# A change to a kernel

A Trainium2 kernel in raw Bass for eight cores. Each change is traced through the code before it is run; then its result is given, and at the end why.

## The inputs

From the reference program:

~~~python
D_MODEL = 2048
BATCH = 8
SEQ = 2048
DEPTH = 1
DEC_BATCH = 16
DEC_SEQ = 32
PAST_LEN = 2048
CHUNK = 64
D_M = D_MODEL // 2
H_M = 4
DH_M = D_M // H_M
D_H = D_MODEL // 2
DH_H = 128
H_H = D_H // DH_H
CONV_W = 4
D_FF = 4 * D_MODEL
EPS = 1e-6
kernel_name = "hybrid_mlstm_hgrn2_streaming_step"
def setup_inputs(seed: int = 0) -> dict:
    key = jax.random.key(seed)
    ks = jax.random.split(key, 24)
    _, n_in = _split_points()
    nrm = jax.random.normal
    b_if = jnp.concatenate([
        0.1 * nrm(ks[7], (DEPTH, H_M)),
        jnp.broadcast_to(jnp.linspace(3.0, 6.0, H_M), (DEPTH, H_M)) + 0.1 * nrm(ks[8], (DEPTH, H_M)),
    ], axis=-1)
    return {
        "x_prompt": nrm(ks[0], (BATCH, SEQ, D_MODEL), jnp.float32),
        "x_sample": nrm(ks[1], (DEC_BATCH, DEC_SEQ, D_MODEL), jnp.float32),
        "cache_mlstm_conv": nrm(ks[2], (DEPTH, DEC_BATCH, CONV_W - 1, 2 * D_M), jnp.float32),
        "state_mlstm_C": 0.3 * nrm(ks[3], (DEPTH, DEC_BATCH, H_M, DH_M, DH_M), jnp.float32),
        "state_mlstm_n": 0.3 * nrm(ks[4], (DEPTH, DEC_BATCH, H_M, DH_M), jnp.float32),
        "state_mlstm_m": 0.5 * nrm(ks[5], (DEPTH, DEC_BATCH, H_M), jnp.float32),
        "state_hgrn_S": 0.3 * nrm(ks[6], (DEPTH, DEC_BATCH, H_H, DH_H, DH_H), jnp.float32),
        "g_mix": 1.0 + 0.02 * nrm(ks[9], (DEPTH, D_MODEL)),
        "w_in": nrm(ks[10], (DEPTH, D_MODEL, n_in)) * D_MODEL ** -0.5,
        "b_if": b_if,
        "w_conv": nrm(ks[11], (DEPTH, CONV_W, 2 * D_M)) * CONV_W ** -0.5,
        "b_conv": 0.02 * nrm(ks[12], (DEPTH, 2 * D_M)),
        "g_mnorm": 1.0 + 0.02 * nrm(ks[13], (DEPTH, H_M, DH_M)),
        "g_hnorm": 1.0 + 0.02 * nrm(ks[14], (DEPTH, D_H)),
        "hgrn_lb_logits": 0.5 * nrm(ks[15], (DEPTH + 1, D_H)),
        "w_branch_a": nrm(ks[16], (DEPTH, D_M, D_MODEL)) * D_M ** -0.5,
        "w_branch_b": nrm(ks[17], (DEPTH, D_H, D_MODEL)) * D_H ** -0.5,
        "w_out": nrm(ks[18], (DEPTH, D_MODEL, D_MODEL)) * D_MODEL ** -0.5,
        "g_ffn": 1.0 + 0.02 * nrm(ks[19], (DEPTH, D_MODEL)),
        "w_ff1": nrm(ks[20], (DEPTH, D_MODEL, D_FF)) * D_MODEL ** -0.5,
        "w_ff2": nrm(ks[21], (DEPTH, D_FF, D_MODEL)) * D_FF ** -0.5,
        "g_final": 1.0 + 0.02 * nrm(ks[22], (D_MODEL,)),
    }
~~~

## The kernel

This version passes the check below. Parts that the changes do not touch are left out, as marked.

~~~python
import numpy as np
from contextlib import ExitStack
import concourse.bass as bass
import concourse.mybir as mybir
from concourse.bass_utils import run_bass_kernel_spmd
F32 = mybir.dt.float32
BF16 = mybir.dt.bfloat16
AF = mybir.ActivationFunctionType
ALU = mybir.AluOpType
D = 2048
NCORE = 8
SEQ = 2048
EPS = 1e-6
C_QK, C_V, C_OM, C_IF, C_FH, C_IH, C_QH, C_GH, C_GA, C_GB = 0, 2048, 3072, 4096, 4104, 5128, 6152, 7176, 8200, 10248
NPART = 4
NHALF = 6
PAGE = 256
U_K, U_Q, U_V, U_QH, U_IH, U_FH, U_OM, U_GH, U_P3, U_OUT, U_FF = 0, 2, 4, 6, 8, 10, 12, 14, 16, 28, 32
CO_ID, CO_MNEG, CO_M01, CO_SEL, CO_BM = 0, 128, 256, 384, 896
CW = 900
PO_GMIX, PO_GFFN, PO_GHN, PO_GMN, PO_WCONV, PO_BCONV, PO_LBL, PO_BIF = 0, 16, 32, 40, 48, 112, 128, 144
PW = 146
class Tally:
    def __init__(self, sem, step, past):
        self.sem, self.step, self.n, self.past, self.here = sem, step, 0, past, {}
    def __call__(self, *name):
        self.n += self.step
        self.here[name] = self.n
        return self.sem, self.step
    def at(self, *name):
        if name in self.here:
            return self.sem, self.here[name]
        return self.sem, 1 if self.past is None else self.past[name]
    def also(self, *name):
        self.here[name] = self.n
    def last(self):
        return self.sem, self.n
class Queue:
    def __init__(self, engine):
        self.engine, self.seen = engine, {}
    def wait_ge(self, sem, value):
        if self.seen.get(sem, 0) < value:
            self.engine.wait_ge(sem, value)
            self.seen[sem] = value
class Buf:
    def __init__(self, tensor, nbytes):
        self.t, self.nbytes = tensor, nbytes
    def v(self, off, dt, *shape):
        return View(self, off, dt, shape)
class View:
    def __init__(self, buf, off, dt, shape):
        esz = 4 if dt == F32 else 2
        n = 1
        for s in shape:
            n *= s
        nb = n * esz
        assert off % 4 == 0 and off + nb <= buf.nbytes, (off, nb, buf.nbytes)
        a = buf.t[:, off // 4:(off + (nb + 3) // 4 * 4) // 4]
        if dt != F32:
            a = a.bitcast(dt)
        a = a[:, 0:n]
        self.flat = a
        if len(shape) == 2:
            a = a.rearrange("p (a b) -> p a b", a=shape[0])
        elif len(shape) == 3:
            a = a.rearrange("p (a b c) -> p a b c", a=shape[0], b=shape[1])
        self.ap, self.buf, self.off = a, buf, off
        self.blocked = len(shape) == 3 and nb == 16384
    def __getitem__(self, k):
        return self.ap[k]
UB = {"K": U_K, "Q": U_Q, "V": U_V, "QH": U_QH, "IH": U_IH, "FH": U_FH}
P12U = [("V", 0), ("K", 0), ("V", 1), ("K", 1), ("QH", 0), ("Q", 0), ("QH", 1), ("Q", 1), ("IH", 0), ("IH", 1), ("FH", 0), ("FH", 1)]
FILL = [(0, 5), (5, 9), (9, 12)]
class Tile:
    def __init__(self, t):
        self.id, self.p = t, t < 4
        self.LB, self.NB, self.n = (128, 4, 512) if self.p else (32, 2, 64)
        self.rows, self.blocks = (128, 4) if self.p else (64, 1)
        self.rh_ok = False
def schedule(tiles):
    steps, groups, order = [], [], []
    lanes = {"a": [], "n": []}
    bg = {"acc": 0.0, "last": "n"}
    count = {"conv": 0, "bank": 0, "p": 0, "s": 0}
    last = {}
    PT, ST = tiles[:4], tiles[4]
    def pull(only=None):
        names = [only] if only else (["n", "a"] if bg["last"] == "a" else ["a", "n"])
        waited = False
        for name in names:
            q = lanes[name]
            while q:
                try:
                    r = next(q[0])
                except StopIteration:
                    q.pop(0)
                    continue
                if r == "w":
                    waited = True
                    break
                bg["last"] = name
                return True
        return waited
    def tick(w=1.0):
        bg["acc"] += w
        while bg["acc"] >= 1.0:
            bg["acc"] -= 1.0
            if not pull():
                bg["acc"] = 0.0
    def drain(only=None):
        while pull(only):
            pass
    def take(ids):
        m = len(order)
        order.extend(ids)
        return [m + i for i in range(len(ids))]
    def group(m, evac):
        groups.append((m, evac))
        return len(groups) - 1
    def xbank():
        count["bank"] = (count["bank"] + 1) % 4
        return 4 + count["bank"]
    def norm_block(job):
        steps.append(("norm.scale", job))
        yield
        yield "w"
        yield "w"
        for half in range(2):
            steps.append(("norm.turn", job, half, xbank()))
            if half == 0:
                yield
        yield
    def norm1(T, xs, xns, blocks=None, gap=4, loaded=False):
        n = len(xs)
        if not loaded:
            for b in range(min(n, T.blocks)):
                steps.append(("x.load", T, xs[b % n], b, b % n))
        for _ in range(gap):
            yield "w"
        for b in range(T.blocks):
            job = ("n1", T, b, xs[b % n], xns[b % len(xns)], None if blocks is None else blocks[b % 2])
            g = norm_block(job)
            yield next(g)
            if b + n < T.blocks:
                steps.append(("x.load", T, xs[(b + n) % n], b + n, (b + n) % n))
            yield from g
            if blocks is not None:
                steps.append(("h.store.block", T, b, blocks[b % 2]))
            if b + n < T.blocks and n == 1:
                for _ in range(5):
                    yield "w"
        if T.p and blocks is None and T.id > 0:
            steps.append(("h.store", T))
    def norm2(T, b):
        yield from norm_block(("n2", T, b, None, None, None))
    def slot(T, kind, u, big=False):
        lane = "p" if T.p else "s"
        k = count[lane]
        if big:
            k += k % 2
        count[lane] = k + (2 if big else 1)
        names = [f"{lane}{(k + i) % 4}" for i in range(2 if big else 1)]
        before = [last[n] for n in names if n in last]
        for n in names:
            last[n] = (names[0], kind, T.id, u)
        return k % 4, names[0], before
    def p12(ctxs, lo, hi, place, pre=None, at=None):
        late = []
        cv = 0
        def flush():
            if late:
                steps.append(late.pop())
        for ui, (kind, u) in enumerate(P12U[lo:hi]):
            if at is not None and ui in at:
                at[ui]()
            (m,) = take([UB[kind] + u])
            ks = {T.id: slot(T, kind, u, kind == "FH" or kind in ("V", "IH") and not T.p) for T in ctxs}
            for j in range(4):
                for T in ctxs:
                    k = ks[T.id]
                    if kind == "QH":
                        steps.append(("qh", T, u, j, group(m, "act"), k))
                        flush()
                        if T.p:
                            tick(1.5)
                        if j == 3:
                            steps.append(("qh.store", T, u, k))
                    elif kind in ("K", "Q"):
                        cv += 1
                        c = count["conv"] = count["conv"] + 1
                        was = {}
                        for name, key in (("pad", (place, cv % 2)), ("acc", (place, cv % 3)), ("sg", (place, cv % 2))):
                            was[name] = last.get((name, key))
                            last[name, key] = c
                        steps.append(("conv", T, kind, u, j, group(m, "act"), c, cv, place, was))
                        flush()
                        late.append(("silu", T, kind, u, j, c, cv, place, was, k))
                        if T.p:
                            tick(0.5)
                    elif kind in ("V", "IH"):
                        if j >= T.blocks:
                            continue
                        if pre is not None and (kind, u) == P12U[0]:
                            pre(j)
                        steps.append(("tok", T, kind, u, j, group(m, "act"), k))
                        flush()
                        if T.p:
                            tick(1.5)
                        if j == T.blocks - 1:
                            steps.append(("tok.store", T, kind, u, k))
                    else:
                        steps.append(("fh", T, u, j, group(m, "act"), k))
                        flush()
                        if T.p:
                            tick(1.5)
                        if j == 3:
                            steps.append(("fh.store", T, u, k))
            if (kind, u) == ("Q", 1):
                flush()
                for T in ctxs:
                    k = slot(T, "G", 0) if T.p else (0, "", [])
                    for gi in range(2):
                        steps.append(("gate", T, gi, group(m, "act"), k))
                    steps.append(("gate.store", T, k))
                    if T is PT[0]:
                        lanes["a"].append(rec_p(T))
        flush()
    def p3(ctxs, hook):
        for i, (kind, u) in enumerate((("OM", 0), ("OM", 1), ("GH", 0), ("GH", 1))):
            (m,) = take([U_OM + i])
            hook(i)
            for j in range(4):
                for T in ctxs:
                    steps.append(("out.gate", T, kind, u, j, group(m, "act" if kind == "OM" else "dve")))
                    if T.p:
                        tick()
        for q in range(4):
            for gi in range(2):
                (m,) = take([U_P3 + 3 * q + gi])
                hook(4 + 3 * q + gi)
                for j in range(4):
                    for T in ctxs:
                        steps.append(("mix.gate", T, q, gi, j, group(m, "act")))
                        if T.p:
                            tick()
            (m,) = take([U_P3 + 3 * q + 2])
            for j in range(4):
                for T in ctxs:
                    ga = group(m, "dve")
                    steps.append(("branch", T, q, j, ga, group(m, "dve")))
                    if T.p:
                        tick()
    def tm_units(ctxs, ids, key, part, final, done=None, squares=False):
        def add(T, m, nb, b):
            steps.append(("add", T, key, part, nb, b, group(m, "dve"), squares))
        for nb in range(2 if final else 4):
            (m,) = take([ids[nb]])
            for T in ctxs:
                for b in range(T.blocks):
                    add(T, m, nb, b)
                    if T.p:
                        tick()
        if final:
            ms = take(ids[2:4])
            for T in ctxs:
                for b in range(T.blocks):
                    for nb in (2, 3):
                        add(T, ms[nb - 2], nb, b)
                        if T.p:
                            tick()
                    if done is not None:
                        done(T, b)
    def ff(ctxs, done, squares=False, mid=None):
        for part in range(NPART):
            if part == 1 and mid is not None:
                mid()
            base = U_FF + part * 8
            for i in range(4):
                (m,) = take([base + i])
                first = part == 0 and i == 0
                for T, j in [(T, j) for T in ctxs for j in range(4)] if first else [(T, j) for j in range(4) for T in ctxs]:
                    if not T.p and first and j == 0:
                        drain("n")
                    steps.append(("relu2", T, part, i, j, group(m, "act")))
                    if T.p:
                        tick()
            tm_units(ctxs, list(range(base + 4, base + 8)), "aT", part, part == NPART - 1, done, squares and part == NPART - 1)
    def final_norm(T, b, place):
        while lanes["a"]:
            yield "w"
        steps.append(("last.sum", T, b, place))
        yield
        steps.append(("last.scale", T, b, place, 0, 1))
        yield
    def final_now(T, b):
        steps.append(("last.sum", T, b, "end"))
        for i in range(2):
            steps.append(("last.scale", T, b, "end", i, 2))
    def rm_gates(T):
        for _ in range(4):
            yield "w"
        steps.append(("g.load", T))
        for _ in range(2):
            yield "w"
        if not T.p:
            for b in range(2):
                steps.append(("rm.load", T, b))
                steps.append(("rh.load", T, b))
        else:
            steps.append(("rm.load", T, 0))
        for _ in range(4):
            yield "w"
        for k in range(5):
            steps.append(("g", T, k))
            yield
        yield "w"
        steps.append(("g", T, 5))
        yield
    def rm_block(T, b):
        steps.append(("rm.score", T, b))
        yield
        yield "w"
        for hp in range(2):
            steps.append(("rm.num", T, b, hp))
            yield
        steps.append(("rm.den", T, b))
        yield
        steps.append(("rm.scale", T, b))
        for hp in range(2):
# ... lines 330 to 373 left out
    def rec_s(T):
        yield from rm_gates(T)
        for b in range(2):
            steps.append(("C.round", T, b))
            yield from rm_block(T, b)
            steps.append(("C.swap", T, b))
            steps.append(("S.round", T, b))
            yield from rh_block(T, b)
            steps.append(("S.swap", T, b))
        steps.append(("ends.s", T))
    def init_states():
        for k in range(8):
            steps.append(("zero", k))
            yield
    first = [norm_block(("n1", PT[0], b, ("x0", b), ("xn0", b % 3), None)) for b in range(4)]
    def pre0(b):
        for bb in ((0, 1, 2) if b == 0 else (b + 2,) if b < 2 else ()):
            next(first[bb])
        for bb in ((0, 1) if b == 0 else (b + 1,) if b < 3 else ()):
            for _ in first[bb]:
                pass
        if b == 3:
            steps.append(("setup",))
            lanes["a"].append(init_states())
# ... lines 398 to 406 left out
    def gains(place):
        steps.append(("gain", place))
        yield
    for t in range(4):
        T = PT[t]
        ctxs = [T] + ([ST] if t == 3 else [])
        def hook(i):
            if i == 2 and t > 0:
                drain("n")
            if i in (4, 7, 10, 13):
                steps.append(("x.in", T, (4, 7, 10, 13).index(i)))
            if i == 5 and t == 3:
                steps.append(("x.in", ST, 0))
            if i == 0 and t == 0:
                bl = [("hb", 0), ("hb", 1)]
                lanes["n"].append(norm1(PT[3], [("x3", 0), ("x3", 1)], [("xnB", 0)], bl, 0, True))
                lanes["n"].append(norm1(ST, [("x3", 0)], [("xnB", 0)], None, 6))
        p3(ctxs, hook)
        drain()
        if t < 3:
            steps.append(("h.load", PT[3], t))
        if t == 2:
            PT[3].rh_ok = False
            lanes["a"].append(rec_p(PT[3]))
            lanes["a"].append(rec_s(ST))
        tm_units(ctxs, list(range(28, 32)), "uT", 0, True, lambda T, b: lanes["n"].append(norm2(T, b)))
        if t < 3:
            p12([PT[3], ST], FILL[t][0], FILL[t][1], "B")
# ... lines 435 to 438 left out
        if t < 3:
            drain("n")
            lanes["a"].append(gains("mid"))
            ff(ctxs, lambda T, b: lanes["n"].append(final_norm(T, b, "mid")), False,
               (lambda: steps.append(("h.load", PT[t + 1], t))) if t < 2 else None)
            drain("a")
        else:
            while len(lanes["n"]) > 1:
                pull("n")
            steps.append(("gain", "end"))
            ff(ctxs, final_now, True)
    return steps, groups, order
def emit(past):
    nc = bass.Bass("TRN2", target_bir_lowering=False)
    es = ExitStack()
    dt_in = lambda name, shape: nc.dram_tensor(name, list(shape), F32, kind="ExternalInput").ap()
    dt_out = lambda name, shape: nc.dram_tensor(name, list(shape), F32, kind="ExternalOutput").ap()
# ... lines 456 to 480 left out
    def buf(name, nbytes):
        return Buf(es.enter_context(nc.sbuf_tensor(name, [128, nbytes // 4], F32)), nbytes)
    def sb(name, dt, *shape):
        n = 4 if dt == F32 else 2
        for s in shape:
            n *= s
        return buf(name, (n + 3) // 4 * 4).v(0, dt, *shape)
# ... lines 488 to 528 left out
    psb = [es.enter_context(nc.psum_tensor(f"psb{i}", [128, 512], F32)) for i in range(8)]
    PSF = lambda bank, off, n, parts=128: psb[bank][0:parts, off:off + n]
    PSB = lambda bank, off, n, parts=128: psb[bank][0:parts, :].bitcast(BF16)[:, off:off + n]
    tiles = [Tile(t) for t in range(5)]
    PT, ST = tiles[:4], tiles[4]
# ... lines 534 to 580 left out
    dram = lambda n, t, shape, dt: nc.dram_tensor(f"{n}{t}", list(shape), dt, kind="Internal").ap()
# ... lines 582 to 591 left out
    def new(name, step):
        tally[name] = Tally(es.enter_context(nc.semaphore(name)), step, past.get(name))
        return tally[name]
    pd, pr, pn = new("pe_dense", 1), new("pe_rec", 1), new("pe_norm", 1)
    ad, ar, an = new("act_dense", 1), new("act_rec", 1), new("act_norm", 1)
    vd, vr, vn = new("dve_dense", 1), new("dve_rec", 1), new("dve_norm", 1)
    W = [new(f"dq_w{i}", 16) for i in range(NHALF)]
    SLOT = {k: new(f"dq_st{k}", 16) for k in ("p0", "p1", "p2", "p3", "s0", "s1", "s2", "s3")}
    Q = {n: new("dq_" + n, 16) for n in (
# ... lines 601 to 617 left out
    def hT_of(T):
        return hTs if not T.p else hT_first[T.id] if T.id < 3 else hT_main
    def x_view(name):
        kind, i = name
        return (b_hg.v(8192, F32, 2048) if kind == "xg" else b_xt.v(16384 + i * 8192, F32, 2048) if kind == "x3" else
                (b_xt if i < 2 else b_rr).v(i % 2 * 8192, F32, 2048))
    def xn_view(name):
        kind, i = name
        return b_uh.v(12288, BF16, 2048) if kind == "xnA" else b_rr.v(16384 + i * 4096, BF16, 2048)
    def hb_view(name):
        return b_rr.v(20480 + name[1] * 4096, BF16, 16, 128)
    def norm_of(job):
        kind, T, b, x, xn, hb = job
        if kind == "n1":
            return x_view(x)[0:T.rows, :], xn_view(xn), hT_of(T) if hb is None else hb_view(hb), T.rows, b, PO_GMIX, b * T.rows if hb is None else 0
        xn2 = b_hg.v(8192 + b % 2 * 4096, BF16, 2048) if T.id < 3 else b_aa.v(12288 - b % 2 * 4096, BF16, 2048)
        return x_of(T)[0:T.rows, b, :], xn2, h2_of(T), T.rows, 8 + b if T.p else 12, PO_GFFN, b * T.rows
    def stage(T, k, dt, *shape):
        return (b_aa if T.p else hgs.buf).v(k * (4096 if T.p else 512), dt, *shape)
    def conv_views(T, cv, place):
        b = b_uh if place == "A" else b_rr
        sg0 = hgs.buf if place == "A" else b_rr
        ns, sl = (1, 512) if T.p else (2, 32)
        pad, acc = b.v(cv % 2 * 2304, F32, ns, sl + 3), b.v(4608 + cv % 3 * 2048, F32, ns, sl)
        sg = sg0.v(0 if place == "A" else 10752, F32, ns, sl) if cv % 2 else rq.buf.v(0, F32, ns, sl)
        return pad, acc, sg, sl
    def rm_in(b, LB):
        if LB == 32:
            return b_rr.v(b * 7168, BF16, 8, LB), b_rr.v(b * 7168 + 512, BF16, 8, LB), b_rr.v(b * 7168 + 1024, BF16, 1024)
        o = b % 2 * 8192
        return b_rr.v(o, BF16, 8, LB), b_rr.v(o + 2048, BF16, 8, LB), b_rr.v(o + 4096, BF16, 1024)
    def rh_in(b, LB):
        if LB == 32:
            o = b * 7168
            return b_rr.v(o + 3072, BF16, 8, LB), b_rr.v(o + 3584, BF16, 1024), b_rr.v(o + 5632, F32, 8, LB)
        o = b % 2 * 8192
        return b_rr.v(o, BF16, 8, LB), b_rr.v(o + 2048, BF16, 1024), b_rr.v(o + 4096, F32, 8, LB)
    R_NEGM, R_T = 14336, 16384
    def gate_rows(T):
        r1 = lambda i: b_rr.v(R_T + 4096 + i * 2048, F32, T.n)
        return b_rr.v(R_T, F32, 2, T.n), b_rr.v(R_T, F32, T.n), b_rr.v(R_NEGM, F32, T.n), r1(0), r1(1), r1(2), r1(3), r1(4)
    def rm_views(LB):
        return (b_rr.v(R_T, BF16, 4, 256), b_rr.v(R_T + 2048, F32, 4, LB), b_rr.v(R_T + 4096, BF16, 4, LB), b_rr.v(R_T + 5120, F32, 2, 256),
                b_rr.v(R_T + 7168, F32, 4, 256), b_rr.v(R_T + 11264, BF16, 1024), b_rr.v(R_T + 13312, BF16, 256))
    def rh_views(LB):
        f4 = lambda i: b_rr.v(R_T + i * 2048, F32, 4, LB)
        h4 = lambda i: b_rr.v(R_T + 8192 + i * 1024, BF16, 4, LB)
        return (f4(0), f4(1), f4(2), f4(3), h4(0), h4(1), h4(2), h4(3), b_rr.v(R_T + 12288, BF16, 4, 128),
                b_rr.v(R_T + 13312, F32, 2, LB), b_rr.v(R_T + 13312, F32, LB))
    def wtile(m):
        lo, hi = wslot[2 * m % NHALF], wslot[(2 * m + 1) % NHALF]
        return lambda kc, c0, c1: (lo if kc < 8 else hi)[:, kc % 8, c0:c1]
# ... lines 670 to 675 left out
    def tensor_program():
# ... lines 677 to 679 left out
        def bank(k):
            if held[k] is not None:
                pe.wait_ge(*held[k][0].at(*held[k][1:]))
        def start_group(g):
            if g >= 4:
                pe.wait_ge(*evac(g - 4).at("free", g - 4))
            m = groups[g][0]
            pe.wait_ge(*W[2 * m % NHALF].at("w", 2 * m))
            pe.wait_ge(*W[(2 * m + 1) % NHALF].at("w", 2 * m + 1))
        def h_ready(T, b=None):
            if not T.p:
                pe.wait_ge(*vn.at("h", "n1", 4, 0, 1))
            elif h_now is not None and (T.id == 3 or h_now[1] == T.id):
                pe.wait_ge(*Q["hld"].at(*h_now))
            else:
                pe.wait_ge(*vn.at("h", "n1", T.id, 3 if b is None else b, 1))
        def rows(g, w, j, src, n, kcs=range(16), kw0=0):
            out = PSF(bank_of(g), 0, n)
            if src.blocked:
                out = out.rearrange("p (a b) -> p a b", a=4)
            ins = None
            for i, kc in enumerate(kcs):
                ins = nc.tensor.matmul(out, lhsT=w(kw0 + i, j * 128, (j + 1) * 128), rhs=src[:, :, kc, :] if src.blocked else src[:, kc, 0:n],
                                       start=(i == 0), stop=(i == len(kcs) - 1))
            return ins
        def toks(g, w, src, b, m, k0=0, k1=16):
            ins = None
            if m == 64:
                for kc in range(k0, k1):
                    for i in range(2):
                        ins = nc.tensor.matmul(pair(g, i), lhsT=src[:, kc, 0:64], rhs=w(kc, i * 256, (i + 1) * 256), start=(kc == 0), stop=(kc == 15))
                return ins
            for kc in range(k0, k1):
                ins = nc.tensor.matmul(PSF(bank_of(g), 0, 512, m), lhsT=src[:, b, kc, :] if src.blocked else src[:, kc, b * m:(b + 1) * m],
                                       rhs=w(kc, 0, 512), start=(kc == 0), stop=(kc == 15))
            return ins
        for s in steps:
# ... lines 717 to 788 left out
            elif k == "g" and s[2] == 5:
                T = s[1]
# ... lines 791 to 929 left out
    def scalar_program():
        act = Queue(nc.scalar)
        A = nc.scalar.activation
        def sigmoid(out, in_, tmp, *name):
            A(out=tmp, in_=in_, func=AF.Exp, scale=-1.0).then_inc(*ad("free", name[1]) if name[0] == "fh" else ad("e", *name))
            act.wait_ge(*ad.last())
            A(out=tmp, in_=tmp, func=AF.Ln, bias=ones_f[:, 0:1]).then_inc(*ad("ln", *name))
            act.wait_ge(*ad.last())
            A(out=out, in_=tmp, func=AF.Exp, scale=-1.0).then_inc(*ad(*name))
        def staged(slot):
            for name, *key in slot[2]:
                act.wait_ge(*SLOT[name].at(*key))
        def staging_left(i):
            for name, key in slots_before[i].items():
                act.wait_ge(*SLOT[name].at(*key))
        def inputs_free(T, b, i):
            if not T.p:
                act.wait_ge(*vr.at("oh", 3, 3))
            elif b < 2 and T.id > 0:
                act.wait_ge(*vr.at("oh", T.id - 1, b + 2))
                if silu_before[i]:
                    act.wait_ge(*vd.at("silu", silu_before[i]))
                if u_before[i]:
                    act.wait_ge(*vd.at("u", *u_before[i]))
                if T.id > 1:
                    act.wait_ge(*vn.at("y", T.id - 2, 3, 0))
        xn_user, squared = {}, None
        def load(name, out, in_, *key):
            act.wait_ge(*Q[name].last())
            nc.scalar.dma_start(out=out, in_=in_).then_inc(*Q[name](*key))
        def blk_load(name, v, src, T, b):
            load(name, v[:].rearrange("p (u c) l -> p u (c l)", u=2), src[T.id][:, :, b].rearrange("p u c l -> p u (c l)"), T.id, b)
        def tok_load(name, v, src, T, b):
            if T.p:
                load(name, v[:].rearrange("p (u n) -> p u n", u=2), src[T.id][:, :, b, :], T.id, b)
            else:
                load(name, v[0:T.LB, :], src[T.id][b * T.LB:(b + 1) * T.LB, :], T.id, b)
        def stored(kind, t):
            for name, *key in stores[kind, t]:
                act.wait_ge(*SLOT[name].at(*key))
        for i_step, s in enumerate(steps):
            k = s[0]
            if k == "conv":
                _, T, kind, u, j, g, c, cv, place, was = s
                pad, acc, sg, sl = conv_views(T, cv, place)
                c16 = u * 4 + j + (0 if kind == "Q" else 8)
                act.wait_ge(*pd.at("mm", g))
                if was["pad"]:
                    act.wait_ge(*vd.at("acc", was["pad"]))
                nc.scalar.copy(out=pad[:, :, 3:3 + sl], in_=PSF(bank_of(g), 0, T.n).rearrange("p (a b) -> p a b", a=1 if T.p else 2)).then_inc(*ad("free", g))
                act.wait_ge(*ad.last())
                if was["acc"]:
                    act.wait_ge(*vd.at("silu", was["acc"]))
                A(out=acc[:], in_=pad[:, :, 3:3 + sl], func=AF.Identity, scale=par[:, PO_WCONV + c16 * 4 + 3:PO_WCONV + c16 * 4 + 4],
                  bias=par[:, PO_BCONV + c16:PO_BCONV + c16 + 1]).then_inc(*ad("acc", c))
            elif k == "silu":
                _, T, kind, u, j, c, cv, place, was, slot = s
                pad, acc, sg, sl = conv_views(T, cv, place)
                act.wait_ge(*vd.at("acc", c))
                if was["sg"]:
                    act.wait_ge(*vd.at("silu", was["sg"]))
                sigmoid(sg[:], acc[:], sg[:], "sg", c)
            elif k == "qh":
                _, T, u, j, g, slot = s
# ... lines 994 to 1096 left out
            elif k == "g.load":
                T = s[1]
# ... lines 1099 to 1160 left out
                    A(out=Dt[l, h, :], in_=PSF(5, h * 128, LB, LB), func=AF.Exp, bias=gtm[l, b, h:h + 1]).then_inc(*(ar("D", *t) if h == 3 else ar("D", *t, h)))
            elif k == "rm.num":
                _, T, b, hp = s
                LB, l, t = T.LB, slice(0, T.LB), (T.id, b)
                isb = rm_views(LB)[3]
                act.wait_ge(*pr.at("intra", *t, hp))
                if hp:
                    act.wait_ge(*vr.at("num", *t, 0))
                nc.scalar.copy(out=isb[l, :, :], in_=PSF((4, 6)[hp], 0, 512, LB).rearrange("p (a c) -> p a c", a=2)).then_inc(*ar("isb", *t, hp))
            elif k == "rm.den":
                _, T, b = s
                l, t = slice(0, T.LB), (T.id, b)
                kw, Dt, Pt, isb, hnum, hm_tm, sqj = rm_views(T.LB)
                act.wait_ge(*vr.at("sm0", *t))
                for h in range(4):
                    act.wait_ge(*ar.last())
                    A(out=sqj[l, :], in_=hnum[l, h, :], func=AF.Square, accum_out=den_sb[l, h:h + 1]).then_inc(*(ar("hh", *t) if h == 3 else ar("hh", *t, h)))
            elif k == "rm.scale":
                _, T, b = s
                l, t = slice(0, T.LB), (T.id, b)
                act.wait_ge(*vr.at("sm1", *t))
                A(out=sm[l, 2, :], in_=sm[l, 1, :], func=AF.Ln, scale=1.0 / 256.0).then_inc(*ar("sm.ln", *t))
                act.wait_ge(*ar.last())
                A(out=sm[l, 5, :], in_=sm[l, 2, :], func=AF.Exp, scale=-0.5).then_inc(*ar("sm.exp", *t))
            elif k == "rm.state":
                _, T, b, hp = s
                for h in (2 * hp, 2 * hp + 1):
                    act.wait_ge(*vr.at("C", T.id, b, h))
                    nc.scalar.copy(out=Cbf[:, h, :, :], in_=Cm[:, h, :, :]).then_inc(*ar("Cbf", T.id, b, h))
            elif k == "rm.turn":
                _, T, b = s
                act.wait_ge(*vr.at("n", T.id, b, 3))
                nc.scalar.copy(out=nbf[:], in_=nm[:]).then_inc(*ar("nbf", T.id, b))
            elif k == "C.round":
                _, T, b = s
                act.wait_ge(*Q["Cin"].at(b))
                act.wait_ge(*Q["nin"].at(b))
                for h in range(4):
                    nc.scalar.copy(out=Cbf[:, h, :, :], in_=Cm[:, h, :, :]).then_inc(*ar("C.round", T.id, b, h))
                nc.scalar.copy(out=nbf[:], in_=nm[:]).then_inc(*ar("C.round", T.id, b))
            elif k == "S.round":
                _, T, b = s
                act.wait_ge(*Q["Sin"].at(b))
                nc.scalar.copy(out=Sbf[:], in_=Sm[:]).then_inc(*ar("S.round", T.id, b))
            elif k == "rh.decay":
                _, T, b, u, i = s
                LB, j0, t = T.LB, 4 * u, (T.id, b, u)
                qhin, iin, fin = rh_in(b, LB)
                k_, a_, w_, e_, qt, kt, qx, kx, khtm, ss, rs = rh_views(LB)
                if i == 0:
                    act.wait_ge(*Q[f"fin{b % 2}"].at(T.id, b))
                    if u:
                        act.wait_ge(*vr.at("kx", T.id, b, 0))
                    for jj in range(4):
                        j = j0 + jj
                        A(out=w_[:, jj, :], in_=fin[:, j, :], func=AF.Ln, scale=oml_t[:, j:j + 1], bias=lb_t[:, j:j + 1]).then_inc(
                            *(ar("w.ln", *t) if jj == 3 else ar("w.ln", *t, jj)))
                elif i == 1:
                    act.wait_ge(*vr.at("w.mid", *t))
                    A(out=e_[:], in_=w_[:], func=AF.Exp).then_inc(*ar("e.mid", *t))
                    A(out=w_[:], in_=w_[:], func=AF.Exp, scale=-1.0).then_inc(*ar("w.inv", *t))
                    act.wait_ge(*vr.at("qt", *t))
                    A(out=e_[:], in_=a_[:], func=AF.Exp).then_inc(*ar("e.all", *t))
                else:
                    act.wait_ge(*vr.at("w.end", *t))
                    A(out=w_[:], in_=w_[:], func=AF.Exp, scale=-1.0).then_inc(*ar("w.end", *t))
                    A(out=aref[:, 2, :], in_=aref[:, 1, :], func=AF.Exp).then_inc(*ar("aref", *t))
            elif k == "rh.score":
                _, T, b, u = s
                l, t = slice(0, T.LB), (T.id, b, u)
                khtm = rh_views(T.LB)[8]
                act.wait_ge(*pr.at("kxT", *t))
                nc.scalar.copy(out=khtm[l, :, :], in_=PSB(5, 0, 512, T.LB).rearrange("p (a c) -> p a c", a=4)).then_inc(*ar("khtm", *t))
            elif k == "rh.out":
                _, T, b, u = s
                j0, t = 4 * u, (T.id, b, u)
                fin = rh_in(b, T.LB)[2]
                e_ = rh_views(T.LB)[3]
                o4 = PSF(6, 0, 512).rearrange("p (a c) -> p a c", a=4)[:, :, 0:T.LB]
                act.wait_ge(*pr.at("o", *t))
                act.wait_ge(*vr.at("kx", *t))
                A(out=e_[:], in_=o4, func=AF.Square).then_inc(*ar("o.sq", *t))
                nc.scalar.copy(out=fin[:, j0:j0 + 4, :], in_=o4).then_inc(*ar("o", *t))
                act.wait_ge(*vr.at("S", *t))
                nc.scalar.copy(out=Sbf[:, j0:j0 + 4, :], in_=Sm[:, j0:j0 + 4, :]).then_inc(*ar("Sbf", *t))
            elif k == "rh.norm":
                _, T, b = s
                rs = rh_views(T.LB)[10]
                act.wait_ge(*pr.at("ss", T.id, b))
                A(out=rs[:], in_=PSF(5, 0, T.LB), func=AF.Ln, scale=1.0 / 1024.0, bias=eps_t[:, :]).then_inc(*ar("rs.ln", T.id, b))
                act.wait_ge(*ar.last())
                A(out=rs[:], in_=rs[:], func=AF.Exp, scale=-0.5).then_inc(*ar("rs", T.id, b))
    def vector_program():
        dve = Queue(nc.vector)
        TT = lambda out, in0, in1, op: nc.vector.tensor_tensor(out=out, in0=in0, in1=in1, op=op)
        STT = lambda out, in0, scalar, in1, op0, op1: nc.vector.scalar_tensor_tensor(out=out, in0=in0, scalar=scalar, in1=in1, op0=op0, op1=op1)
        SCAN = lambda out, d0, d1, init, op0, op1: nc.vector.tensor_tensor_scan(out=out, data0=d0, data1=d1, initial=init, op0=op0, op1=op1)
        COPY = lambda out, in_: nc.vector.tensor_copy(out=out, in_=in_)
        TS1 = lambda out, in0, s1, op0: nc.vector.tensor_scalar(out=out, in0=in0, scalar1=s1, scalar2=None, op0=op0)
        def fill(ap, value, *name):
            nc.vector.memset(ap, value).then_inc(*vd(*name))
        for s in steps:
            k = s[0]
            if k == "begin":
                dve.wait_ge(*Q["cst"].at("ident"))
                COPY(ident_b[:], cst[:, CO_ID:CO_ID + 128]).then_inc(*vn("ident"))
                nc.vector.memset(eps_t[:], EPS).then_inc(*vn("eps"))
            elif k == "setup":
                fill(hist_p[:], 0.0, "hist")
                fill(ones_f[:], 1.0, "ones_f")
                fill(ones5[:], 1.0, "ones5")
                fill(segm[:], 1.0, "segm1")
                dve.wait_ge(*vd.last())
                fill(segm[:].rearrange("p (a b) -> p a b", a=4)[:, :, 0:1], 0.0, "segm")
                fill(segs[:], 1.0, "segs1")
                dve.wait_ge(*vd.last())
                fill(segs[:].rearrange("p (a b) -> p a b", a=4)[:, :, 0:1], 0.0, "segs")
                dve.wait_ge(*Q["cst"].at("rest"))
                COPY(ident4[0:4, :], cst[0:4, CO_ID:CO_ID + 4]).then_inc(*vd("ident4"))
                COPY(bmask[0:4, :], cst[0:4, CO_BM:CO_BM + 4]).then_inc(*vd("bmask"))
                COPY(selm[0:4, :, :].rearrange("p a b -> p (a b)"), cst[0:4, CO_SEL:CO_SEL + 512]).then_inc(*vd("selm"))
                for i4 in range(4):
                    COPY(mask4[:, i4, :], cst[:, CO_M01:CO_M01 + 128]).then_inc(*vd("mask4", i4))
                COPY(mneg1[:], cst[:, CO_MNEG:CO_MNEG + 128]).then_inc(*vd("setup"))
                TT(oml_t[:], par[:, PO_LBL:PO_LBL + 8], par[:, PO_LBL + 8:PO_LBL + 16], ALU.subtract).then_inc(*vd("oml"))
                dve.wait_ge(*ad.at("lb"))
                nc.vector.tensor_scalar(out=oml_t[:], in0=lb_t[:], scalar1=-1.0, scalar2=1.0, op0=ALU.mult, op1=ALU.add).then_inc(*vd("oml2"))
                dve.wait_ge(*vd.last())
                TS1(noml_t[:], oml_t[:], -1.0, ALU.mult).then_inc(*vd("noml"))
            elif k == "zero":
                v = (Cbf, nbf, nm, m_in, Cm, Sbf, Sm, Pt0)[s[1]]
                nc.vector.memset(v[:], 0.0).then_inc(*vr("zero", s[1]))
            elif k == "conv":
                _, T, kind, u, j, g, c, cv, place, was = s
                pad, acc, sg, sl = conv_views(T, cv, place)
                c16 = u * 4 + j + (0 if kind == "Q" else 8)
                hist = hist_p if T.p else hist_s
                wc = lambda i: par[:, PO_WCONV + c16 * 4 + i:PO_WCONV + c16 * 4 + i + 1]
                if not T.p:
                    dve.wait_ge(*Q["cconv"].at("cconv"))
                COPY(pad[:, :, 0:3], hist[:, c16, :, :]).then_inc(*vd("head", c))
                dve.wait_ge(*ad.at("free", g))
                dve.wait_ge(*vd.at("head", c))
                COPY((hist_p if T.p else tail_s)[:, c16, :, :], pad[:, :, sl:sl + 3]).then_inc(*vd("tail", c))
                dve.wait_ge(*ad.at("acc", c))
                for i in (2, 1, 0):
                    STT(acc[:], pad[:, :, i:i + sl], wc(i), acc[:], ALU.mult, ALU.add).then_inc(*(vd("acc", c) if i == 0 else vd("acc", c, i)))
                    if i:
                        dve.wait_ge(*vd.last())
            elif k == "silu":
                _, T, kind, u, j, c, cv, place, was, slot = s
                pad, acc, sg, sl = conv_views(T, cv, place)
                dst = stage(T, slot[0], BF16, T.NB, 4, T.LB)[:, :, j, :]
                by_block = lambda v: v[:].rearrange("p a b -> p (a b)").rearrange("p (a b) -> p a b", a=T.NB)
                dve.wait_ge(*ad.at("sg", c))
                for name, *key in slot[2]:
                    dve.wait_ge(*SLOT[name].at(*key))
                STT(dst, by_block(acc), 1.0 if kind == "Q" else 1.0 / 16.0, by_block(sg), ALU.mult, ALU.mult).then_inc(*vd("silu", c))
            elif k == "norm.scale":
                job = s[1]
                x, xn, dst, LB, sc, gcol, t0 = norm_of(job)
                dve.wait_ge(*an.at("rstd", *norm_key(job)))
                TS1(xn[0:LB, :], x, ssq[0:LB, sc:sc + 1], ALU.mult).then_inc(*vn("xn", *norm_key(job)))
            elif k == "norm.turn":
                _, job, half, bk = s
                x, xn, dst, LB, sc, gcol, t0 = norm_of(job)
                gb = par[:, gcol + half * 8:gcol + half * 8 + 8].unsqueeze(2).broadcast_to([128, 8, LB])
                h8 = slice(half * 8, half * 8 + 8)
                out = dst[:, t0 // 128, h8, :] if dst.blocked else dst[:, h8, t0:t0 + LB]
                dve.wait_ge(*pn.at("turn", *norm_key(job), half))
                if job[5] is not None and job[2] >= 2:
                    dve.wait_ge(*Q[f"hs{job[2] % 2}"].at(3, job[2] - 2))
                dve.wait_ge(*Q["par"].at("par"))
                TT(out, PSB(bk, 0, 1024).rearrange("p (a c) -> p a c", a=8)[:, :, 0:LB], gb, ALU.mult).then_inc(*vn("h", *norm_key(job), half))
            elif k == "out.gate":
                _, T, kind, u, j, g = s
                sg, tmp, ch, kk = sg_of(T), tmp_of(T), u * 4 + j, (j + 1) % 2
                if kind == "OM":
                    v, gain = hm(T), par[:, PO_GMN + ch:PO_GMN + ch + 1]
                    dve.wait_ge(*ad.at("free", g))
                    dve.wait_ge(*vr.at("hT", T.id, T.NB - 1))
                    STT(v[:, ch, :], v[:, ch, :], gain, sg[:, kk, :], ALU.mult, ALU.mult).then_inc(*vd("gated", T.id, kind, ch))
                else:
                    v, gain = oh(T), par[:, PO_GHN + ch:PO_GHN + ch + 1]
                    dve.wait_ge(*ad.at("sg.o", g))
                    TT(tmp[:, kk, :], PSF(bank_of(g), 0, T.n), sg[:, kk, :], ALU.mult).then_inc(*vd("free", g))
                    dve.wait_ge(*vr.at("oh", T.id, T.NB - 1))
                    dve.wait_ge(*vd.last())
                    STT(v[:, ch, :], v[:, ch, :], gain, tmp[:, kk, :], ALU.mult, ALU.mult).then_inc(*vd("gated", T.id, kind, ch))
            elif k == "branch":
                _, T, q, j, ga, gb = s
                sab, tmp, uT = sab_of(T), tmp_of(T), uT_of(T)
                dve.wait_ge(*pd.at("mm", ga))
                dve.wait_ge(*ad.at("free", mix_gate[T.id, q, 1, j]))
                if q or j:
                    dve.wait_ge(*vd.at("u", T.id, q * 4 + j - 1))
                TT(tmp[:, 0, :], PSF(bank_of(ga), 0, T.n), sab[:, j, :], ALU.mult).then_inc(*vd("free", ga))
                dve.wait_ge(*pd.at("mm", gb))
                TT(tmp[:, 1, :], PSF(bank_of(gb), 0, T.n), sab[:, 4 + j, :], ALU.mult).then_inc(*vd("free", gb))
                dve.wait_ge(*vd.last())
                TT(uT[:, q * 4 + j, :], tmp[:, 0, :], tmp[:, 1, :], ALU.add).then_inc(*vd("u", T.id, q * 4 + j))
            elif k == "add":
                _, T, key, part, nb, b, g, squares = s
                xa = x_of(T)[0:T.rows, b, nb * 512:(nb + 1) * 512]
                dve.wait_ge(*pd.at("mm", g))
                if key == "uT":
                    dve.wait_ge(*Q[f"xr{'p' if T.p else 's'}{b}"].at(T.id))
                if T.p:
                    TT(xa, PSF(bank_of(g), 0, 512), xa, ALU.add).then_inc(*vd("free", g))
                else:
                    TT(xa[:, 0:256], pair(g, 0), xa[:, 0:256], ALU.add).then_inc(*vd("half", g))
                    TT(xa[:, 256:512], pair(g, 1), xa[:, 256:512], ALU.add).then_inc(*vd("free", g))
                vd.also("x", T.id, b, key, part, nb)
            elif k == "last.sum":
                _, T, b, place = s
                if place == "end":
                    LB, sc = T.rows, 4 + b if T.p else 13
                    dve.wait_ge(*ad.at("sq", T.id, b, 3))
                    nc.vector.tensor_reduce(out=ssq[0:LB, sc:sc + 1], in_=ssq4[0:LB, b if T.p else 4, :], axis=mybir.AxisListType.X,
                                            op=ALU.add).then_inc(*vn("sum", T.id, b))
            elif k == "last.scale":
                _, T, b, place, i, n = s
                LB, sc = T.rows, 4 + b if T.p else 13
                cs = slice(i * 2048 // n, (i + 1) * 2048 // n)
                xb = x_of(T)[0:LB, b, cs]
                dve.wait_ge(*an.at("rstd", "last", T.id, b))
                dve.wait_ge(*Q["gf"].at("gf", gain_no[T.id]))
                STT(xb, xb, ssq[0:LB, sc:sc + 1], gain_view(place)[0:LB, cs], ALU.mult, ALU.mult).then_inc(*vn("y", T.id, b, i))
            elif k == "g":
                _, T, i = s
                gv, wg, negM, t1, F_, G_, M_, e1 = gate_rows(T)
                q, LB, n, t = slice(0, 4), T.LB, T.n, T.id
                if i == 1:
                    dve.wait_ge(*Q["gin"].at(t))
                    TS1(F_[q, :], gv[q, 1, :], 0.0, ALU.min).then_inc(*vr("g.min", t))
                    dve.wait_ge(*ar.at("g.ln", t))
                    dve.wait_ge(*vr.last())
                    TT(t1[q, :], F_[q, :], t1[q, :], ALU.subtract).then_inc(*vr("g.lf", t))
                elif i == 2:
                    dve.wait_ge(*vr.at("g.lf", t))
                    SCAN(F_[q, :], ones_f[q, 0:1].broadcast_to([4, n]) if T.p else segs[q, 0:n], t1[q, :], 0.0, ALU.mult, ALU.add).then_inc(*vr("F", t))
                    dve.wait_ge(*vr.last())
                    TT(G_[q, :], gv[q, 0, :], F_[q, :], ALU.subtract).then_inc(*vr("G", t))
                    dve.wait_ge(*vr.last())
                    if T.p:
                        SCAN(M_[q, :], G_[q, :], G_[q, :], m_in[q, 0:1], ALU.max, ALU.max).then_inc(*vr("M", t))
                    else:
                        dve.wait_ge(*Q["cm"].at("cm"))
                        for b in range(T.NB):
                            cs = slice(b * LB, (b + 1) * LB)
                            SCAN(M_[q, cs], G_[q, cs], G_[q, cs], m_ins[q, b:b + 1], ALU.max, ALU.max).then_inc(*(vr("M", t) if b else vr("M", t, 0)))
                elif i == 3:
                    dve.wait_ge(*vr.at("M", t))
                    TS1(negM[q, :], M_[q, :], -1.0, ALU.mult).then_inc(*vr("negM", t))
                elif i == 4:
                    TT(F_[q, :], F_[q, :], M_[q, :], ALU.add).then_inc(*vr("FM", t))
                    dve.wait_ge(*vr.last())
                    if T.p:
                        dve.wait_ge(*ar.at("g.e", t, 0))
                        COPY(m_in[q, 0:1], F_[q, n - 1:n]).then_inc(*vr("m", t))
                    else:
                        for b in range(T.NB):
                            COPY(m_out[q, b:b + 1], F_[q, (b + 1) * LB - 1:(b + 1) * LB]).then_inc(*(vr("m", t) if b else vr("m", t, 0)))
                    for b in range(T.NB):
                        dve.wait_ge(*ar.at("g.e", t, b))
                        TS1(rexp[q, b, :], bmask[q, 0:4], e1[q, (b + 1) * LB - 1:(b + 1) * LB], ALU.mult).then_inc(
                            *(vr("rexp", t) if b == T.NB - 1 else vr("rexp", t, b)))
                elif i == 5:
                    dve.wait_ge(*pr.at("gates", t))
                    COPY(decb[:, 0:T.NB, :], PSF(7, 0, 4 * T.NB).rearrange("p (a b) -> p a b", a=T.NB)).then_inc(*vr("decb", t))
                    COPY(gtm[0:LB, 0:T.NB, :], PSF(7, 64, 16 * T.NB, LB).rearrange("p (a b) -> p a b", a=T.NB)).then_inc(*vr("gtm", t))
            elif k == "rm.score":
                _, T, b = s
                LB, l, t = T.LB, slice(0, T.LB), (T.id, b)
                kw, Dt, Pt, isb, hnum, hm_tm, sqj = rm_views(LB)
                dve.wait_ge(*pr.at("kT", *t))
                dve.wait_ge(*vr.at("gtm", T.id))
                TT(kw[l, :, :], PSB(6, 0, 1024, LB).rearrange("p (a c) -> p a c", a=4), gtm[l, b, 4:8].unsqueeze(2).broadcast_to([LB, 4, 256]),
                   ALU.mult).then_inc(*vr("kw", *t))
                dve.wait_ge(*ar.at("D", *t))
                TT(Pt[l, :, :], PSF(4, 0, 512, LB).rearrange("p (a c) -> p a c", a=4)[:, :, 0:LB], Dt[l, :, :], ALU.mult).then_inc(*vr("P", *t))
# ... lines 1442 to 1489 left out
            elif k == "rh.decay":
                _, T, b, u, i = s
                LB, j0, t = T.LB, 4 * u, (T.id, b, u)
                MID = LB // 2 - 1
# ... lines 1494 to 1552 left out
    def gpsimd_program():
        pool = Queue(nc.gpsimd)
        for h in range(2 * len(order)):
            i = h % NHALF
            if h == 2:
# ... lines 1558 to 1565 left out
    def sync_program():
        sp = Queue(nc.sync)
        x_user = {("x0", b): ("n1", 0, b) for b in range(4)}
        def copy(name, out, in_, *key):
            sp.wait_ge(*Q[name].last())
            nc.sync.dma_start(out=out, in_=in_).then_inc(*Q[name](*key))
        def store(slot, out, in_, *key):
            sp.wait_ge(*SLOT[slot[1]].last())
            nc.sync.dma_start(out=out, in_=in_).then_inc(*SLOT[slot[1]](*key))
        def inputs_free(T, b, i):
            if not T.p:
                sp.wait_ge(*vr.at("oh", 3, 3))
            elif b < 2 and T.id > 0:
                sp.wait_ge(*vr.at("oh", T.id - 1, b + 2))
                if silu_before[i]:
                    sp.wait_ge(*vd.at("silu", silu_before[i]))
                if u_before[i]:
                    sp.wait_ge(*vd.at("u", *u_before[i]))
                if T.id > 1:
                    sp.wait_ge(*vn.at("y", T.id - 2, 3, 0))
        def stored(kind, t):
            for name, *key in stores[kind, t]:
                sp.wait_ge(*SLOT[name].at(*key))
        def blk_load(name, v, src, T, b):
            copy(name, v[:].rearrange("p (u c) l -> p u (c l)", u=2), src[T.id][:, :, b].rearrange("p u c l -> p u (c l)"), T.id, b)
        for i_step, s in enumerate(steps):
# ... lines 1592 to 1623 left out
            elif k == "silu" and s[4] == 3:
                _, T, kind, u, j, c, cv, place, was, slot = s
                dst = (kS if kind == "K" else qS)[T.id]
                sp.wait_ge(*vd.at("silu", c))
# ... lines 1628 to 1655 left out
            elif k == "h.store":
                T = s[1]
# ... lines 1658 to 1741 left out
def build_program():
    _, counted = emit({})
    return emit(counted)[0]
def _consts():
    c = np.zeros((128, CW), np.float32)
    c[:, CO_ID:CO_ID + 128] = np.eye(128, dtype=np.float32)
    s = np.arange(128)[:, None]
    l = np.arange(128)[None, :]
    c[:, CO_MNEG:CO_MNEG + 128] = np.where(s <= l, 0.0, -30000.0)
    c[:, CO_M01:CO_M01 + 128] = (s <= l).astype(np.float32)
    for h in range(4):
        c[h, CO_SEL + h * 128:CO_SEL + (h + 1) * 128] = 1.0
        c[h, CO_BM + h] = 1.0
    return c
# ... lines 1756 to 1773 left out
_NC_CACHE = {}
def kernel(x_prompt, x_sample, cache_mlstm_conv, state_mlstm_C, state_mlstm_n, state_mlstm_m, state_hgrn_S,
# ... lines 1776 to 1816 left out
    C_ = lambda a, n: a.reshape(n, 128, 4, 2, 256).transpose(0, 2, 4, 3, 1).reshape(1, n, 4, 256, 256)
    n_ = lambda a, n: a.reshape(n, 128, 4, 2).transpose(0, 2, 3, 1).reshape(1, n, 4, 256)
    S_ = lambda a, n: a.reshape(n, 128, 8, 128).transpose(0, 2, 1, 3).reshape(1, n, 8, 128, 128)
# ... lines 1820 to 1830 left out
~~~

## The check

Each version is built for the chip and then run in the instruction-level simulator with its race detector on. The run must end, and the outputs must be finite and agree with the reference within bounds. A version can fail by a data race, a semaphore race, a deadlock, NaN or inf, wrong values, a read of memory that it has not written, or a refusal by the build. The simulator fills memory that was never written with NaN and refuses most reads of bytes that still belong to an earlier tile.

## Change 1, to the kernel above

~~~diff
--- before.py
+++ after.py
@@ -166,7 +166,7 @@
         return k % 4, names[0], before
     def p12(ctxs, lo, hi, place, pre=None, at=None):
         late = []
-        cv = 0
+        nth = 0
         def flush():
             if late:
                 steps.append(late.pop())
@@ -186,7 +186,8 @@
                         if j == 3:
                             steps.append(("qh.store", T, u, k))
                     elif kind in ("K", "Q"):
-                        cv += 1
+                        cv = (3 * (((nth + 1) // 2 if len(ctxs) == 2 else nth) % 2) + 4 * (nth % 3)) % 6
+                        nth += 1
                         c = count["conv"] = count["conv"] + 1
                         was = {}
                         for name, key in (("pad", (place, cv % 2)), ("acc", (place, cv % 3)), ("sg", (place, cv % 2))):
@@ -1298,6 +1299,8 @@
                 wc = lambda i: par[:, PO_WCONV + c16 * 4 + i:PO_WCONV + c16 * 4 + i + 1]
                 if not T.p:
                     dve.wait_ge(*Q["cconv"].at("cconv"))
+                if was["pad"]:
+                    dve.wait_ge(*vd.at("acc", was["pad"]))
                 COPY(pad[:, :, 0:3], hist[:, c16, :, :]).then_inc(*vd("head", c))
                 dve.wait_ge(*ad.at("free", g))
                 dve.wait_ge(*vd.at("head", c))
~~~

### Trace

1. The hunks, in order.
 - Hunk 1: in `p12` the counter `cv = 0` becomes `nth = 0`.
 - Hunk 2: `cv` is now computed from `nth` and `len(ctxs)`. It selects pad (`cv % 2 * 2304`), acc (`4608 + cv % 3 * 2048`), sg (`cv % 2`) and the `last` keys behind `was`.
 - Hunk 3: in the vector `conv` step, a wait on `vd.at("acc", was["pad"])` is added before the head COPY into `pad[:, :, 0:3]`.

2. Values of `cv`. Modulo 2 the formula gives the parity term; modulo 3, `4 * (nth % 3)` gives `nth % 3`.
 - One ctx: the parities are 0,1,0,1 and the acc slots 0,1,2,0, so nth 0..5 give cv 0,1,2,3,4,5.
 - Two ctxs: `(nth + 1) // 2 % 2` gives 0,1,1,0,0,1,1,0; nth 0..3 give cv 0,1,5,0. Even nth is PT[3], odd is ST.
 - So ST at nth 1 and PT[3] at nth 2 share a pad and an sg. Before, PT[3] always held one parity and ST the other.
 - FILL[0] has units K0 and K1, hence 16 convs; the last, nth 15, has parity 0.

3. Bounds. A prompt pad is 515 × 4 = 2060 bytes and an ST pad 2 × 35 × 4 = 280, in a 2304-byte slot. acc ends at 4608 + 3 × 2048 = 10752, where place B's odd sg begins. No new bytes are reached.

4. Does `was` name the true previous user? `last[name, key] = c` is keyed by the same `cv % 2` and `cv % 3` that `conv_views` uses, with `place`. For nth 2 in B, `was["pad"]` and `was["sg"]` are c−1, and `was["acc"]` is c−3's user. The bookkeeping follows the new assignment, and across p12 calls `last` persists.

5. Pad sharing between layouts. ST's heads land on elements 0–2 and 35–37, while a prompt tile's Identity reads elements 3–514 of that slot. Could the ST head (nth 3 does not share with nth 2, but nth 5 shares with 6, and nth 3 with 4) overwrite elements still being read?
 - In a two-ctx call the sharing neighbours are ST then PT[3], whose head writes only 0–2. PT[3] then ST (nth 2 to nth 5) also share, two convs apart.
 - Either way the DVE now executes `dve.wait_ge(*vd.at("acc", was["pad"]))` first. That count comes after `dve.wait_ge(*ad.at("acc", c))` and the three STTs of the earlier conv, so ACT's Identity and the DVE reads have both ended.

6. ACT's own write to the pad, `nc.scalar.copy(out=pad[:, :, 3:3 + sl]...)`, follows `act.wait_ge(*vd.at("acc", was["pad"]))`. The old tail COPY incremented vd earlier than that acc. Head and body of one conv touch disjoint columns in both layouts: 0–2 against 3–514, and 0–2, 35–37 against 3–34, 38–69.

7. Is there a cycle when neighbours share? Step order is conv n, silu n−1, conv n+1, silu n. ACT conv n+1 waits for DVE acc n, which needs no ACT step after conv n. DVE conv n+1 waits on an increment its own queue already issued. ACT silu n waits for DVE silu n−1, which needs ACT's `sg` n−1, issued before. ACT conv n+1 waits for silu n−2, also issued earlier. No cycle forms.

8. Call boundaries. In a 16-conv call acc ends on 15 % 3 = 0 and the next begins on 0; `was["acc"]` is then the last silu, emitted by the closing `flush()`. In B, parity also ends 0 and begins 0, so pad and sg waits refer to c−1, again already emitted.

9. sg. The writer waits `vd.at("silu", was["sg"])`, then its Exp, Ln, Exp are chained by `ad.last()`; the DVE reads after `ad.at("sg", c)`. `rq` serves even parity in both places under different keys, as in the base. The first conv now takes `rq` rather than the second; between place A's last conv and B's first lie other ACT steps. The calls at lines 398–406 and the other users of `rq` are left out, so that part is not decided here.

10. The rec loads into `b_rr` wait on `silu_before[i]`, whose construction is left out; vd rises in program order on one engine, so a later silu count covers the earlier pads whatever slot they took. The semaphores keep one incrementing engine each, and both emit passes count identically since no increment was added.

11. Weighing. No fault was found. The riskiest new access is the head COPY into a pad just used by the other tile's layout; the added `vd.at("acc", was["pad"])` wait closes it. The residual doubt is the unseen users of `rq`. The forecast is a pass, with somewhat less overlap.

Verdict before the run: it passes the check (chance of passing: 88 in 100).

### Result

The version passed the check. It also gave the right result on a Trainium2 chip.

## Why change 1 passed

A near version failed with a data race:

~~~text
RaceCondition: Single-core race (core 0)
WRITE(rr) without proper synchronization with prior op READ(rr) which is DVE instruction #734, but this WRITE is only synchronized with DVE instructions through #733.
Prior Instruction I-32148 : DVE TensorScalarPtr out=[dt.float32@rr_set+1664:[[7680, 128], [1, 64]]] in=[dt.float32@rr_set+576:[[7680, 128], [35, 2], [1, 32]], dt.float32@par_set+80:[[146, 128], [1, 1]], dt.float32@rr_set+1664:[[7680, 128], [1, 64]]] op0=AluOpType.mult reverse0=False op1=AluOpType.add reverse1=False apply_transpose=False is_tensor_scalar_addr=False is_scalar_tensor_tensor=True is_tensor_tensor_scan=False negate_second_output=False  update:S[dve_dense]++1
[cut]
~~~

From that version to this one:

~~~diff
--- before.py
+++ after.py
@@ -1300,4 +1300,6 @@
                 if not T.p:
                     dve.wait_ge(*Q["cconv"].at("cconv"))
+                if was["pad"]:
+                    dve.wait_ge(*vd.at("acc", was["pad"]))
                 COPY(pad[:, :, 0:3], hist[:, c16, :, :]).then_inc(*vd("head", c))
                 dve.wait_ge(*ad.at("free", g))
~~~

With two contexts the new `cv` has parities 0,1,1,0,0,1,1,0, so neighbouring convolutions share a pad: nth 1 (decode tile) and nth 2 (`PT[3]`) are both in slot 1. The riskiest write is nth 2's head `COPY(pad[:, :, 0:3], ...)`. The added `dve.wait_ge(*vd.at("acc", was["pad"]))` holds it until the last tap of the previous user has completed.

The near version lacks that wait. Its message shows the last tap of a decode convolution: pad at element 576 (byte 2304, slot 1), accumulator at 1664 (byte 6656, slot 1), which fits `cv` 1. The tap before it is covered by `dve.wait_ge(*vd.last())`, hence "through #733". The printed part does not name the writer, but the repair singles out that head copy, whose elements 576 to 578 the tap reads. ACT's body copy already waits for the same `acc` count, and the convolution's later DVE writes follow `dve.wait_ge(*vd.at("head", c))`, so the added wait newly orders the head copy alone.

The passing kernel alternated pads, so a whole convolution lay between users. Its `dve.wait_ge(*vd.at("head", c))` waits on the same rising counter, past the earlier last tap.

The deciding rule comes from the message: DVE issue order alone does not order this write after the read. The Trainium skill's VectorE page says a next op that is not held starts earlier, but measures only read-after-write. The near version on a chip: not run.

The trace in hindsight. The forecast was right, and step 5 decided it by closing the head copy with the added wait.

- Step 3, "No new bytes are reached", is false for the printed B calls. There `PT[3]` always had odd `cv`, so the convolutions put only the decode tile's 280 and 256 bytes in pad slot 0 and `rq`; at nth 0 `PT[3]` now takes 2060 and 2048 bytes there. The slots' bounds still hold.
- Step 4, "`was["acc"]` is c−3's user", is false. At nth 2 it is the call's first use of slot 2, so in the printed B calls any earlier user is the previous 16-convolution call's nth 14 (14 % 3 = 2); nth 15 uses slot 0.
- Step 5, "(nth 2 to nth 5) also share, two convs apart", is wrong in its count alone: they do share, but 5 − 2 = 3, with two convolutions between them.
- Step 8, "emitted by the closing `flush()`", is false. In `FILL[0]` the `QH` step's `flush()` emits it; in `FILL[1]` the one under `("Q", 1)` does.

Steps 9 and 10 rested partly on left-out lines. For the checked inputs the pass settles the `rq` doubt in the simulator; the chip's right result is separate evidence.

To carry over. When a change of buffer rotation lets neighbouring users share a slot, find every write into it, the small head write included, and check that each waits for the previous user's last read, even on the same VectorE queue. Spacing between users may have supplied that wait before.
